# A change to a kernel

A Trainium2 kernel in Tile. Each change is traced through the code before it is run; then its result is given, and at the end why.

## The inputs

From the reference program:

~~~python
D_MODEL = 1024
BATCH = 1
SEQ = 1024
DEPTH = 1
CHUNK = 64
LEFT_CHUNKS = 8
BAND = (LEFT_CHUNKS + 1) * CHUNK
ATT_HEADS = 8
ATT_HEAD_DIM = 64
ATT_WIDTH = ATT_HEADS * ATT_HEAD_DIM
MAX_REL_DIST = 128
SGU_CHUNK = 128
SGU_GROUPS = 4
SGU_WIDTH = 512
SGU_GROUP_DIM = SGU_WIDTH // SGU_GROUPS
N_BRANCHES = 2
IN_WIDTH = 3 * ATT_WIDTH + 2 * SGU_WIDTH + N_BRANCHES * D_MODEL
D_FF = -(-(8 * D_MODEL) // (3 * 256)) * 256
EPS = 1e-6
kernel_name = "hybrid_chunk_attn_sgu_block"
_first_inputs = setup_inputs
_narrow_inputs = setup_inputs
~~~

The reference program's inputs, by name, type and shape:

~~~text
x: float32 [1, 1024, 1024]
norm_mix: float32 [1, 1024]
w_in: float32 [1, 1024, 4608]
att_rel_bias: float32 [1, 8, 257]
sgu_norm_gain: float32 [1, 512]
sgu_norm_bias: float32 [1, 512]
sgu_w: float32 [1, 4, 128, 128]
sgu_b: float32 [1, 4, 128]
w_br_att: float32 [1, 512, 1024]
w_br_sgu: float32 [1, 512, 1024]
b_gate: float32 [1, 2, 1024]
w_out: float32 [1, 1024, 1024]
norm_ffn: float32 [1, 1024]
w_ffn_in: float32 [1, 1024, 5632]
w_ffn_out: float32 [1, 2816, 1024]
norm_final: float32 [1024]
~~~

## The kernel

This version passes the check below. Parts that the changes do not touch are left out, as marked.

~~~python
from contextlib import ExitStack
from itertools import chain
import numpy as np
import concourse.bass as bass
import concourse.tile as tile
from concourse import mybir
from concourse._compat import with_exitstack
from concourse.masks import make_identity
F32 = mybir.dt.float32
F32R = mybir.dt.float32r
AF = mybir.ActivationFunctionType
OP = mybir.AluOpType
P = 128
D = 1024
S = 1024
KB = D // P
HALF = 512
NT = S // P
HEADS = 8
DH = 64
PAIRS = HEADS // 2
BANDT = 5
GROUPS = 4
DFF = 2816
# ... lines 25 to 35 stand in the diff
SUM_AT, SPREAD_AT = 12, 8
EPS = 1e-6
NEG = -1e30
GELU_A = 0.044715
GELU_C = 0.7978845608028654
@with_exitstack
def encoder_block(ctx: ExitStack, tc: tile.TileContext, xT, w_in, w_v, w_vs, w_att, w_sgu, w_out,
                  w_ffn_in, w_ffn_out, rel, sgu_wT, sgu_rows, sgu_b, vecs, out):
    nc = tc.nc
    PSUM = bass.MemoryType.PSUM
    const = ctx.enter_context(tc.tile_pool(name="const", bufs=1))
    slots = ctx.enter_context(tc.tile_pool(name="slots", bufs=36))
    wpool = ctx.enter_context(tc.tile_pool(name="wpool", bufs=2))
    tmps = ctx.enter_context(tc.tile_pool(name="tmps", bufs=4))
    small = ctx.enter_context(tc.tile_pool(name="small", bufs=4))
    dram = ctx.enter_context(tc.tile_pool(name="dram", bufs=1, space=bass.MemoryType.DRAM))
    mixer = ctx.enter_context(ExitStack())
    more = mixer.enter_context(tc.tile_pool(name="more", bufs=4))
    ps_d = ctx.enter_context(tc.tile_pool(name="ps_d", bufs=2, space=PSUM))
    banks = ctx.enter_context(ExitStack())
    ps_w = banks.enter_context(tc.tile_pool(name="ps_w", bufs=1, space=PSUM))
    ctx.enter_context(tc.manual_schedule())
    def slot(name, shape=(P, S), dt=F32, pool=slots):
        return pool.tile(list(shape), dt, name=name, tag="slot")
    def tmp(name):
        return tmps.tile([P, HALF], F32, name=name, tag="tmp")
    halves = (slice(0, HALF), slice(HALF, S))
# ... lines 63 to 68 left out
    def wide_ps(name, tag, shape=(P, S)):
        if psum["wide"] is None:
# ... lines 71 to 73 left out
    def block(name, src, cols, keep=None, lo_engine=None):
        units.append(dict(name=name, src=src, cols=cols, keep=keep, lo_engine=lo_engine))
        return units[-1]
    state = {"dma": 0, "split": 0, "current": None, "due": None}
    def two_slots(name, pool=slots):
        return [slot(f"{name}_{part}", dt=F32R, pool=pool) for part in ("hi", "lo")]
    def hi_lo_slot(name):
        t = slot(name, (P, 2, HALF), F32R)
        return t[:, 0], t[:, 1]
    def weight_parts(name, pool=wpool):
        return [pool.tile([P, D], F32R, name=f"{name}_{part}", tag=part) for part in ("hi", "lo")]
    def dma_to(n):
        while state["dma"] < min(n, len(units)):
            u = units[state["dma"]]
            u["raw"] = wpool.tile([P, u["cols"]], F32, name=u["name"] + "_raw", tag="raw")
            nc.sync.dma_start(u["raw"], u["src"])
            state["dma"] += 1
    def split_unit(step):
        u = units[state["split"]]
        dma_to(state["split"] + 1)
        u["hi"], u["lo"] = (u["keep"] or weight_parts)(u["name"])
        u["hi"], u["lo"] = u["hi"][:, :u["cols"]], u["lo"][:, :u["cols"]]
        for a in range(0, u["cols"], step):
            hi, lo, raw = (u[part][:, a:min(a + step, u["cols"])] for part in ("hi", "lo", "raw"))
            nc.scalar.copy(hi, raw)
            yield 1
            (u["lo_engine"] or nc.gpsimd).tensor_tensor(out=lo, in0=raw, in1=hi.bitcast(F32), op=OP.subtract)
            yield 1
        state["split"] += 1
        state["current"] = None
    def split_to(n):
        while state["split"] < min(n, len(units)):
            drain(state["current"] or split_unit(D))
    def split_some():
        if state["current"] is None and state["split"] < min(state["due"], len(units)):
            state["current"] = split_unit(HALF)
        if state["current"] is not None:
            next(state["current"], 0)
    def split_soon(n):
        if state["due"] is None:
# ... lines 114 to 116 left out
    def begin(u):
        n = units.index(u)
# ... lines 119 to 121 left out
    def split(dst, src, lo_engine=None):
        hi, lo = dst
        nc.scalar.copy(hi, src)
        (lo_engine or nc.gpsimd).tensor_tensor(out=lo, in0=src, in1=hi.bitcast(F32), op=OP.subtract)
    def passes(u, k, rhs):
        hi, lo = rhs
        wh, wl = u["hi"][:, k * P:(k + 1) * P], u["lo"][:, k * P:(k + 1) * P]
        return ((wh, hi), (wh, lo), (wl, hi))
    def half_unit(u, rhs, s, ps):
        kc = len(rhs)
        for k in range(kc):
            for i, (w, x) in enumerate(passes(u, k, rhs[k])):
                nc.tensor.matmul(ps, w, x[:, s], start=k == 0 and i == 0, stop=k == kc - 1 and i == 2)
                yield
    def put_low(low):
        engine, lo, src, hi = low.pop(0)
        engine.tensor_tensor(out=lo, in0=src, in1=hi, op=OP.subtract)
    def multiply(ps, weights, blocks, first):
        wh, wl = weights
        last = len(blocks) - 1
        for k, (hi, lo) in enumerate(blocks):
            ws = slice(k * P, (k + 1) * P)
            for n, (w, x) in enumerate(((wh, hi), (wh, lo), (wl, hi))):
                nc.tensor.matmul(ps, w[:, ws], x, start=first and k == 0 and n == 0, stop=k == last and n == 2,
                                 skip_group_check=True)
    pending = []
    def late_ops(keep, n=None):
        while len(pending) > keep and n != 0:
            if next(pending[0], 0) == 0:
                pending.pop(0)
            elif n is not None:
                n -= 1
    def dense(u, rhs, evac):
        begin(u)
        for half in range(2):
            ps = dense_ps(f"{u['name']}_{half}")
            s = slice(half * HALF, (half + 1) * HALF)
            late_ops(1)
            yield from half_unit(u, rhs, s, ps)
            if half:
                split_soon(units.index(u) + 3)
            ops = evac(half, s, ps)
            if ops is not None:
                pending.append(ops)
    def take(gen, n):
        for _ in range(n):
            if next(gen, 0) == 0:
                return
    def drain(*gens):
        for g in gens:
            for _ in g:
                pass
    qw, kw, uw = {}, {}, {}
    for j in range(PAIRS):
        qw[j] = block(f"wq{j}", w_in[j], D)
        kw[j] = block(f"wk{j}", w_in[4 + j], D)
        if j == 0:
            vw = [block(f"wv{i}", w_v[i], D, keep=two_slots, lo_engine=nc.vector if i >= 2 else None) for i in range(4)]
        for g in {1: (0,), 2: (1,), 3: (2, 3)}.get(j, ()):
            uw[g] = block(f"wu{g}", w_in[8 + g], D)
    gw, bw = [], {}
    for b, wb in enumerate((w_att, w_sgu)):
        for j in range(KB):
            if b == 0 and j < 2:
                gw.append(block(f"wg{j}", w_in[12 + KB * j], D))
            bw[b, j] = block(f"wb{b}_{j}", wb[j], HALF)
            if b == 0 and j == 1:
                vsw = [block(f"wvs{i}", w_vs[i], D, keep=lambda n, i=i: two_slots(n, late if i < 3 else slots)) for i in range(4)]
# ... lines 190 to 198 left out
    def inverse_rms(name, ss, n):
# ... lines 200 to 202 left out
        nc.vector.tensor_scalar(a, ss, 1.0 / D, EPS, op0=OP.mult, op1=OP.add)
        return newton(y, a, t)
    def newton(y, a, t):
# ... lines 206 to 208 left out
        nc.vector.scalar_tensor_tensor(y, t, 1.5, y, op0=OP.add, op1=OP.mult)
        return y
    def sum_features(name, acc, n, tag="v"):
        ps = wide_ps(name, tag, (P, HALF if tag == "v" else S))
        for i in range(n):
            nc.tensor.matmul(ps[:, i:i + 1], acc[:, i * P:(i + 1) * P], ones, start=True, stop=True)
# ... lines 215 to 219 left out
    acc = slot("acc")
    def load_x(k, parts=1):
        x.append(slot(f"x{k}"))
        xg.append((slot(f"xh{k}", dt=F32R), slot(f"xl{k}", dt=F32R)))
        for s in halves if parts == 2 else (slice(0, S),):
            nc.sync.dma_start(x[k][:, s], xT[k * P:(k + 1) * P, s])
            yield 1
            hi, lo = (part[:, s] for part in xg[k])
            nc.scalar.activation(hi, x[k][:, s], AF.Copy, scale=g_mix[:, k:k + 1])
            nc.vector.scalar_tensor_tensor(lo, x[k][:, s], g_mix[:, k:k + 1], hi.bitcast(F32),
                                           op0=OP.mult, op1=OP.subtract)
    def square_x(k):
        q = acc if k == 0 else slot(f"xq{k}")
# ... lines 233 to 236 left out
        if k:
            nc.vector.tensor_tensor(out=acc, in0=acc, in1=q, op=OP.add)
    def load_first(c0, c1):
        s = slice(c0 * P, c1 * P)
        for u in (qw[0], kw[0]):
            if c0 == 0:
                for part in ("raw", "hi", "lo"):
                    u[part] = wpool.tile([P, D], F32 if part == "raw" else F32R, name=u["name"] + part, tag=part)
            nc.sync.dma_start(u["raw"][:, s], u["src"][:, s])
        yield 1
        for u in (qw[0], kw[0]):
            hi, lo, raw = (u[part][:, s] for part in ("hi", "lo", "raw"))
            nc.scalar.copy(hi, raw)
            nc.gpsimd.tensor_tensor(out=lo, in0=raw, in1=hi.bitcast(F32), op=OP.subtract)
# ... lines 251 to 256 left out
    next(first_x)
    next(first_w)
    next(first_x)
    drain(first_w, first_x, load_x(1), load_first(2, 4))
    for k in range(2, KB):
        drain(load_x(k))
        square_x(k - 2)
        if k == 2:
            drain(load_first(4, KB))
            state["dma"] = state["split"] = 2
# ... lines 267 to 272 left out
    for _ in range(WAKE):
        nc.tensor.transpose(awake, ident, ident)
    first = [dense_ps("q0a"), dense_ps("q0b"), *(wide_ps(f"k0{n}", "v", (P, HALF)) for n in "ab")]
    for k in range(KB):
        of_k = [(i, half, n) for i in range(2) for n in range(3) for half in range(2)]
        for i, half, n in of_k if k else sorted(of_k, key=lambda x: x[1]):
            w, b = passes((qw, kw)[i][0], k, xg[k])[n]
            nc.tensor.matmul(first[2 * i + half], w, b[:, halves[half]], start=k == 0 and n == 0,
                             stop=k == KB - 1 and n == 2)
    def project(ps, pieces, t):
        for k in range(KB):
            u, i = pieces[k // 2], k % 2
            wh, wl = (u[part][:, i * HALF:(i + 1) * HALF] for part in ("hi", "lo"))
            hi, lo = (x[:, t * P:(t + 1) * P] for x in xg[k])
            for n, (a, b) in enumerate(((hi, wh), (hi, wl), (lo, wh))):
# ... lines 288 to 291 left out
    v = [slot(f"v{i}", (P, HEADS, 2, DH), F32R) for i in range(NT)]
    rstd = slot("rstd")
    rstd_tok = const.tile([P, NT], F32, name="rstd_tok")
    def head_operands(j):
        return {n: slot(f"{n}{j}", dt=F32R) for n in ("qa", "qb", "ka", "kb")}
    def head_evac(o, a, b, scale=None):
        def evac(half, s, ps):
            t = tmp("qkt")
            if scale is None:
# ... lines 301 to 304 left out
            nc.scalar.copy(o[a][:DH, s], t[:DH])
            yield 1
            nc.scalar.copy(o[b][DH:, s], t[DH:])
            yield 1
            nc.gpsimd.tensor_tensor(out=o[a][DH:, s], in0=t[:DH], in1=o[a][:DH, s].bitcast(F32), op=OP.subtract)
            nc.gpsimd.tensor_tensor(out=o[b][:DH, s], in0=t[DH:], in1=o[b][DH:, s].bitcast(F32), op=OP.subtract)
# ... lines 311 to 325 left out
    for t in range(NT):
# ... lines 327 to 331 left out
        elif t == 1:
# ... lines 333 to 336 left out
            for evac, tiles in ((q_evac(qk[0]), first[:2]), (k_evac(qk[0]), first[2:])):
                for half in range(2):
                    drain(evac(half, halves[half], tiles[half]))
            drain(turn_queries(0, 0))
        drain(matmuls)
# ... lines 342 to 364 left out
    def scores(i):
# ... lines 366 to 372 left out
        parts = 2 if nb == BANDT else 1
# ... lines 374 to 381 left out
        low, tot, inv = (small.tile([P, 1], F32, name=f"{n}{i}", tag=n) for n in ("low", "tot", "inv"))
# ... lines 383 to 403 left out
        hi = pairs[h][:, t % 2]
        lo = apool.tile([P, band], F32R, name=f"ptl{i}", tag="ptl")
# ... lines 406 to 409 left out
    def values(i):
        h, t = steps[i]
        e = live.pop(i)
        hi, lo = e["pt"]
# ... lines 414 to 426 left out
        first = [max(0, t + n - BANDT) for n in range(2)]
# ... lines 428 to 442 left out
    def put_values(i):
# ... lines 444 to 449 left out
        low = apool.tile([P, 2 * P], F32, name=f"low{i}", tag="low", bufs=1)[:DH]
# ... lines 451 to 472 left out
    gu = []
# ... lines 474 to 496 left out
    with tc.tile_pool(name="apool", bufs=2) as apool:
# ... lines 498 to 539 left out
        for s in halves:
            for j in range(PAIRS):
                split([x[:, s] for x in attT[j]], att[j][:, s], nc.gpsimd if j == 2 and s is halves[0] else nc.vector)
            drain(filler)
# ... lines 544 to 547 left out
    late = mixer.enter_context(tc.tile_pool(name="late", bufs=6))
    psum.update(dense=[(ps_d, "dense", 2)] * 2 + [(ps_w, "v", 2)] * 2, n=-1)
    vh = []
    rows = slot("rows", (P, 2, HALF))
# ... lines 552 to 555 left out
    def gate_values():
# ... lines 557 to 564 left out
        def gelu_end(t):
            y = vh[t // 2][:, t % 2]
            drain(rest.pop(t)(y))
# ... lines 568 to 580 left out
        for t in range(NT):
            ps = dense_ps(f"vs{t}")
            drain(project(ps, vsw, t))
# ... lines 584 to 586 left out
            drain(cubic())
# ... lines 588 to 593 left out
            if 2 < t < 5:
                after = units.index(vsw[-1]) + 1
# ... lines 596 to 607 left out
    def mix_positions(g):
        pair = sgu[g] = two_slots(f"sgu{g}")
# ... lines 610 to 612 left out
        for half in range(2):
            s = slice(half * HALF, (half + 1) * HALF)
            m = tmp("mixed")
            nc.vector.tensor_tensor(out=m.rearrange("p (n t) -> p n t", n=4), in0=mp[:, 4 * half:4 * half + 4],
                                    in1=mix[:, 1, g][:, None, :].to_broadcast([P, 4, P]), op=OP.add)
            nc.vector.scalar_tensor_tensor(m, m, 0.5, gu[g][:, s], op0=OP.mult, op1=OP.mult)
            split([d[:, s] for d in pair], m)
# ... lines 620 to 622 left out
    merged = [[None] * KB for _ in range(2)]
    def split_merged(half, js):
        for j in js:
            if merged[half][j - j % 2] is None:
                tiles = [slot(f"merged{part}{half}_{j}", (P, 2, HALF), F32R) for part in ("hi", "lo")]
                for n in range(2):
                    merged[half][j - j % 2 + n] = [t[:, n] for t in tiles]
            nc.scalar.copy(merged[half][j][0], of_branch(0, half, j))
        yield 1
        for j in js:
            hi, lo = merged[half][j]
            nc.vector.tensor_tensor(out=lo, in0=of_branch(0, half, j), in1=hi.bitcast(F32), op=OP.subtract)
    def branch_evac(b, j):
        def evac(half, s, ps):
            if j % 2 == 0:
                branch[b, half].append(slot(f"br{b}_{half}_{j}", (P, 2, HALF)))
            dst = of_branch(b, half, j)
            if j:
                nc.scalar.copy(dst, ps)
            else:
                nc.vector.tensor_tensor(out=dst, in0=ps, in1=early[b][:, s], op=OP.mult)
                if b:
                    sum_ = of_branch(0, half, 0)
                    nc.gpsimd.tensor_tensor(out=sum_, in0=sum_, in1=dst, op=OP.add)
        return evac
    right_m, xn, low_m = {}, [], []
    def at(k, half):
        return xn[k][half] if k == KB - 1 else xn[k][:, halves[half]]
    def put_m(name, k, src, tiles, n, engine=nc.vector):
        hi, lo = (t[:, n] for t in tiles)
        right_m.setdefault(name, []).append((hi, lo))
        nc.scalar.copy(hi, src)
        low_m.append((engine, lo, src, hi.bitcast(F32)))
        if len(low_m) > 1:
            put_low(low_m)
    def minus(dst, a, b):
        nc.vector.tensor_tensor(out=dst, in0=a, in1=b, op=OP.subtract)
    def gate_operands():
        raw, tiles = [], None
        for k in range(KB):
            raw.append(slot(f"xn{k}", pool=late if k < 6 else more))
            nc.sync.dma_start(raw[k], xT[k * P:(k + 1) * P, :])
        def norm(k, s):
            last = k == KB - 1
            dst = tmp("xn7")[:, :] if last and s == halves[1] else raw[k][:, s]
            nc.vector.scalar_tensor_tensor(dst, raw[k][:, s], g_mix[:, k:k + 1], rstd[:, s], op0=OP.mult, op1=OP.mult)
            return dst
        xn.append(norm(0, slice(0, S)))
        yield 1
        for k in range(KB):
            if k + 2 < KB:
                xn.append(norm(k + 1, slice(0, S)))
                yield 1
            elif k + 2 == KB:
                xn.append([norm(k + 1, s) for s in halves])
                yield 1
            name = "b11" if k < 4 else "b21"
            if k % 2 == 0:
                tiles = [slot(f"{name}{x}{k}", (P, 2, HALF), F32R) for x in "hl"]
            put_m(name, k, at(k, 0), tiles, k % 2, nc.gpsimd if k % 2 else nc.vector)
            yield 1
        for k in range(4):
            if k % 2 == 0:
                tiles = [slot(f"t1{x}{k}", (P, 2, HALF), F32R) for x in "hl"]
# ... lines 687 to 689 left out
        put_low(low_m)
# ... lines 691 to 702 left out
    def other_operands_m():
        tiles = []
        for k in range(4):
            tiles.append([slot(f"t23{x}{k}", (P, 2, HALF), F32R, pool=more if k == 0 and x == "h" else slots) for x in "hl"])
# ... lines 707 to 711 left out
        for k in range(4):
            tiles[k] = [slot(f"t4b22{x}{k}", (P, 2, HALF), F32R, pool=more if k == 3 else late) for x in "hl"]
# ... lines 714 to 717 left out
        put_low(low_m)
    for half, s in enumerate(halves):
        gate_of_first(0, s)
    ending = iter(())
    for j in range(KB):
        if j == 1:
            for n, _ in enumerate(dense(gw[1], xg, early_gate(1))):
                if n % 12 == 11:
                    split_to(units.index(vsw[n // 12]) + 1)
        for n, _ in enumerate(dense(bw[0, j], attT, branch_evac(0, j))):
            if n % 4 == 3:
                next(ending, 0)
        if j == 1:
            ending = gate_values()
            next(ending)
# ... lines 733 to 739 left out
    order_m = [(p[0], int(p[1])) for p in "11 12 21 61 51 71 22 41 31 62 13 52 72 23 42 32 63 53 73 33 43".split()]
    order_m += [(p, j) for j in range(4, KB) for p in "1625734"]
    moving = {"1": "b11", "2": "b21", "3": "b22", "4": "t4", "5": "t1", "6": "t2", "7": "t3"}
    bank_of = {"1": ("c1", True), "2": ("c1", False), "5": ("c3", True), "3": ("c3", False),
               "6": ("c2", True), "7": ("c2", False), "4": ("c2", False)}
    raws_m, parts_m, state_m = {}, {}, {"next": 0}
    live_m = {j: {} for j in range(1, KB)}
    def load_gate(b, j, half=None):
        if j < KB:
            src = w_in[12 + KB * b + j]
            if b:
                raws_m[b, j, half] = places[:, half]
                nc.sync.dma_start(raws_m[b, j, half], src[:, halves[half]])
            else:
                t = wpool.tile([P, D], F32, name=f"wg{b}_{j}", tag="raw")
                nc.sync.dma_start(t, src)
                raws_m[b, j, 0], raws_m[b, j, 1] = (t[:, s] for s in halves)
    def prepare_m(n):
        while state_m["next"] < min(n, len(order_m)):
            i = state_m["next"]
            p, j = order_m[i]
            if i % 2 == 0:
                parts_m[i // 2] = weight_parts(f"wm{i}")
            a11, a12, a21, a22 = (raws_m.get((b, j, half)) for b in range(2) for half in range(2))
# ... lines 764 to 766 left out
            if p == "6":
                live_m[j]["s3"] = combine(late.tile([P, HALF], F32, name=f"s3_{j}", tag="s3", bufs=1), OP.subtract, a11, a21)
                combine(a21, OP.add, a21, a22)
                src = combine(a11, OP.subtract, a21, a11)
            elif p == "3":
                src = combine(a12, OP.subtract, a12, a11)
            else:
                src = {"1": a11, "2": a12, "4": a22, "5": a21, "7": live_m.get(j, {}).get("s3")}[p]
            c = slice(i % 2 * HALF, (i % 2 + 1) * HALF)
            split([x[:, c] for x in parts_m[i // 2]], src, nc.vector if p in "67" else None)
            if p == "3":
                load_gate(0, j + 2)
            elif p in "54":
                load_gate(1, j + 1, int(p == "4"))
            state_m["next"] += 1
    def product_m(i):
        p, j = order_m[i]
        e = live_m[j]
        name, first = (f"p{p}", True) if p in "12" else bank_of[p]
        if first:
            e[name] = dense_ps(f"m{name}_{j}")
        multiply(e[name], [x[:, i % 2 * HALF:(i % 2 + 1) * HALF] for x in parts_m[i // 2]], right_m[moving[p]], first)
    def collect_m(i):
# ... lines 790 to 796 left out
        def whole():
            js = {2: (0, 1), 3: (2, 3), 5: (4, 5), 6: (6,), 7: (7,)}.get(j, ())
            if js:
                yield 1
                yield from split_merged(0, js)
                yield 1
                yield from split_merged(1, js)
        if p == "1":
            e["s"] = of_branch(1, j - 1, 0) if j < 3 else late.tile([P, HALF], F32, name=f"p1_{j}", tag="p1", bufs=1)
            nc.scalar.copy(e["s"], e["p1"])
        elif p == "2":
            x = tmp(f"ga{j}")
            op(vector, x, e["p2"], e["s"], OP.add)
# ... lines 810 to 813 left out
        elif p == "6":
            e["g"] = tmp(f"gb{j}")
            op(vector, e["g"], e["c2"], e["s"], OP.add)
        elif p == "5":
            e["m"] = tmp(f"gd{j}")
            op(vector, e["m"], e["c3"], e["s"], OP.add)
        elif p == "7":
            x = e["m"]
            op(vector, x, e["c2"], x, OP.add)
# ... lines 823 to 826 left out
        elif p == "3":
            x = e["g"]
            op(vector, x, e["c3"], x, OP.add)
# ... lines 830 to 833 left out
            yield 1
            op(vector, of_branch(0, 1, j), x, e["m"], OP.add)
        elif p == "4":
            x = tmp(f"gc{j}")
            op(vector, x, e["c2"], e["s"], OP.add)
            yield 1
            gate(1, x, x)
            yield 1
            op(vector, x, x, of_branch(1, 0, j), OP.mult)
            op(vector, of_branch(0, 0, j), x, of_branch(0, 0, j), OP.add)
            yield from whole()
    for j in range(KB):
        for n, _ in enumerate(dense(bw[1, j], sgu, branch_evac(1, j))):
            if n % 6 == 5:
                next(ending, 0)
        if j == KB - 2:
            places = slot("places", (P, 2, HALF), pool=more)
            load_gate(0, 1)
            load_gate(0, 2)
            load_gate(1, 1, 0)
            load_gate(1, 1, 1)
# ... lines 855 to 868 stand in the diff
        prepare_m(i + 3 + (i == 0))
        if (p, j) == ("2", KB - 1):
            load_w(0)
            load_w(1)
        if (p, j) == ("3", KB - 1):
            split_w(0)
        if (p, j) == ("4", KB - 1):
            load_w(2)
            split_w(1)
        product_m(i)
        for g in pending[:]:
            if next(g, 0) == 0:
                pending.remove(g)
        g = collect_m(i)
        if next(g, 0):
            pending.append(g)
        take(ending, (4, 3, 3, 3, 2, 2)[i] if i < 6 else 0)
    while pending:
        for g in pending[:]:
            if next(g, 0) == 0:
                pending.remove(g)
    mixer.close()
    ffn = ctx.enter_context(ExitStack())
    fpool = ffn.enter_context(tc.tile_pool(name="fpool", bufs=2))
    def ftmp(name):
        return fpool.tile([P, HALF], F32, name=name, tag="ftmp", bufs=6)
    h = []
    h_dram = dram.tile([KB, P, S], F32, name="h_dram")
    act_dram = dram.tile([FB, P, S], F32, name="act_dram")
    def add_squares(acc, x, first, engine):
        if first:
            nc.scalar.activation(acc, x, AF.Square)
            return
        q = tmp("sq")[:, :x.shape[1]]
        nc.scalar.activation(q, x, AF.Square)
        engine.tensor_tensor(out=acc, in0=acc, in1=q, op=OP.add)
    def residual(j):
        if j < KB:
            h.append(slot(f"h{j}"))
            nc.sync.dma_start(h[j], xT[j * P:(j + 1) * P, :])
    def operand(name):
        return [[slot(f"{name}{part}{i}", (P, 2, HALF), F32R) for i in range(2)] for part in "hl"]
    def put(name, k, src, lo_engine):
        split([x[k // 2][:, k % 2] for x in right[name]], src, lo_engine)
    right = {}
# ... lines 914 to 920 stand in the diff
        if f + 1 < AHEAD:
            order += [("5", f + 1), ("4", f)]
        elif f + 1 < FB:
            order += [("1", f + 1), ("4", f), ("2", f + 1)]
        else:
            order += [("4", f)]
# ... lines 927 to 934 stand in the diff
        if f < FB:
            load_raw(f, 0)
            load_raw(f, 1)
    def combine(name, op, x, y):
        t = fpool.tile([P, HALF], F32, name=name, tag="sum", bufs=3)
        nc.vector.tensor_tensor(out=t, in0=x, in1=y, op=op)
        return t
    def prepare_to(n):
        while state_f["next"] < min(n, len(order)):
            i = state_f["next"]
# ... lines 945 to 951 stand in the diff
                src = sums["s2"] = combine(f"s2_{f}", OP.subtract, sums["s1"], g0)
            elif p == "3":
                src = combine(f"s4_{f}", OP.subtract, g1, sums["s2"])
            elif p == "7":
# ... lines 956 to 975 stand in the diff
        x = h[j][:, halves[half]]
        if first:
            nc.scalar.activation(acc[half], x, AF.Square)
        else:
            q = tmp("sq")
# ... lines 981 to 987 stand in the diff
            nc.sync.dma_start(h_dram[j], h[j])
    def do_lazy(n):
        for _ in range(min(n, len(lazy))):
            lazy.pop(0)()
    banks_w = {}
    def product_w(j, half, ks=range(KB)):
        if ks[0] == 0:
            banks_w[j, half] = dense_ps(f"wo{j}_{half}")
        for k in ks:
            for n, (w, x) in enumerate(passes(parts_w[j], k, merged[half][k])):
                nc.tensor.matmul(banks_w[j, half], w, x, start=k == 0 and n == 0, stop=k == KB - 1 and n == 2,
                                 skip_group_check=True)
# ... lines 1000 to 1039 stand in the diff
            bc = dense_ps("bc2_0")
# ... lines 1041 to 1050 stand in the diff
        e = live.setdefault(f, {})
        name, first = bank_of[p]
        if first:
            e[name] = dense_ps(f"{name}_{f}")
        multiply(e[name], [x[:, i % 2 * HALF:(i % 2 + 1) * HALF] for x in parts[i // 2]],
                 [[x[k // 2][:, k % 2] for x in right[moving[p]]] for k in range(4)], first)
        if i % 2:
            del parts[i // 2]
    def store_act(f, half, x):
        nc.sync.dma_start(act_dram[f][:, halves[half]], x)
    def collect(i):
        p, f = order[i]
        e = live[f]
        if p == "1":
            if f < 2:
                e["sg"] = [ftmp(f"p1_{f}"), ftmp(f"g0_{f}")]
            else:
                t = slot(f"sg{f}", (P, 2, HALF))
                e["sg"] = [t[:, 0], t[:, 1]]
            nc.scalar.copy(e["sg"][0], e["c1"])
        elif p == "2":
            nc.scalar.activation(e["sg"][1], e["c1"], AF.Silu)
        elif p == "5":
            e["p15"] = ftmp(f"p15_{f}")
            nc.vector.tensor_tensor(out=e["p15"], in0=e["c3"], in1=e["sg"][0], op=OP.add)
        elif p == "6":
            e["g"] = tmp(f"g{f}")
            nc.vector.tensor_tensor(out=e["g"], in0=e["c2"], in1=e["sg"][0], op=OP.add)
        elif p == "3":
            nc.vector.tensor_tensor(out=e["g"], in0=e["c3"], in1=e["g"], op=OP.add)
            nc.scalar.activation(e["g"], e["g"], AF.Silu)
        elif p == "7":
            u = tmp(f"u1_{f}")
            nc.vector.tensor_tensor(out=u, in0=e["c2"], in1=e["p15"], op=OP.add)
            nc.vector.tensor_tensor(out=u, in0=u, in1=e["g"], op=OP.mult)
            store_act(f, 1, u)
        else:
            u = tmp(f"u0_{f}")
            nc.vector.tensor_tensor(out=u, in0=e["c2"], in1=e["sg"][0], op=OP.add)
            nc.vector.tensor_tensor(out=u, in0=u, in1=e["sg"][1], op=OP.mult)
            store_act(f, 0, u)
            del live[f]
    b12, t12, b22 = [], [], []
    def at(tiles, k):
        return tiles[k // 2][:, k % 2]
    def fill(tiles, name):
        tiles.extend(slot(f"{name}{i}", (P, 2, HALF)) for i in range(2))
    def other_operands(bc):
        low = []
# ... lines 1100 to 1106 stand in the diff
        fill(t12, "t12")
        right["t1"] = operand("t1")
        for k in range(4):
            normed(k, halves[1], bc, at(b12, k))
            nc.vector.tensor_tensor(out=at(t12, k), in0=at(b12, k), in1=at(exact, k), op=OP.subtract)
            put_later("t1", k, at(t12, k))
            yield 1
        fill(b22, "b22f")
        right["t2"] = operand("t2")
        for k in range(4):
            normed(4 + k, halves[1], bc, at(b22, k))
            nc.vector.tensor_tensor(out=at(t12, k), in0=at(b22, k), in1=at(t12, k), op=OP.subtract)
            put_later("t2", k, at(t12, k))
            yield 1
        right["b22"] = operand("b22")
        for k in range(4):
            put_later("b22", k, at(b22, k))
            yield 1
        for name, tiles, x, y in (("t3", b12, b22, b12), ("t4", exact[2:], exact[2:], t12)):
            right[name] = operand(name)
            for k in range(4):
                nc.vector.tensor_tensor(out=at(tiles, k), in0=at(x, k), in1=at(y, k), op=OP.subtract)
                put_later(name, k, at(tiles, k))
                yield 1
        put_low(low)
    order_g = [(0, r, p) for p, r in (("1", 0), ("1", 1), ("1", 2), ("2", 0), ("1", 3), ("2", 1), ("2", 2), ("2", 3))]
    order_g += [(c, r, p) for c in range(PARTS) for r in range(4) for p in ("1652734" if c else "65734")]
# ... lines 1134 to 1173 stand in the diff
    for i in range(last_pair - 5):
        prepare_to(i + 4)
# ... lines 1176 to 1191 stand in the diff
    staged, right_g, act = {}, {}, {}
    def stage_act(f):
        staged[f] = slot(f"stage{f}")
        nc.sync.dma_start(staged[f], act_dram[f])
    def operands_g(c):
        low = []
        one, two = ([staged.pop(6 * c + 3 * i + k) for k in range(3)] for i in range(2))
        x = {n: [t[:, halves[h]] for t in ts] for n, ts, h in
             (("b11", one, 0), ("b12", one, 1), ("b21", two, 0), ("b22", two, 1))}
        x.update(t1=x["b11"], t2=x["b11"], t3=x["b12"], t4=x["b21"])
        sums = dict(t1=("b12", "b11"), t2=("b22", "t1"), t3=("b22", "b12"), t4=("b21", "t2"))
        n = 0
        for name in ("b11", "t1", "t2", "b21", "t3", "b22", "t4") if c else ("b11", "b21", "t1", "t2", "t3", "b22", "t4"):
            right_g[c, name] = []
            for k in range(3):
                src = x[name][k]
                if name in sums:
                    y, z = (x[m][k] for m in sums[name])
                    nc.vector.tensor_tensor(out=src, in0=y, in1=z, op=OP.subtract)
                hi, lo = hi_lo_slot(f"{name}_{c}_{k}")
                right_g[c, name].append((hi, lo))
                nc.scalar.copy(hi, src)
                low.append((nc.vector if LOW_G[min(c, 1)][n] else nc.gpsimd, lo, src, hi.bitcast(F32)))
                n += 1
                if len(low) > 1:
                    put_low(low)
                yield 1
        put_low(low)
    parts_g, state_g = {}, {"next": 0}
    def prepare_g(n):
        while state_g["next"] < min(n, len(order_g)):
            i = state_g["next"]
            t = wpool.tile([P, D], F32R, name=f"g{i}", tag=("raw", "raw", "hi", "lo", "hi", "lo")[i % 6])
            nc.sync.dma_start(t[:, :2 * W3].bitcast(F32), g_dram[i])
            parts_g[i] = t[:, :W3], t[:, W3:2 * W3]
            state_g["next"] += 1
    banks_g = {}
    def product_g(i):
        c, r, p = order_g[i]
        name, first = bank_of[p]
        if first:
            banks_g[name, r] = dense_ps(f"{name}_{c}_{r}")
        multiply(banks_g[name, r], parts_g.pop(i), right_g[c, moving[p]], first)
    def collect_g(i):
        c, r, p = order_g[i]
        if p == "1" and c == 0:
            nc.scalar.copy(first_g[:, r], banks_g["c1", r])
            return
        name, row, half = {"1": ("c1", None, None), "2": ("c1", 0, 0), "5": ("c3", 1, 1), "3": ("c3", 0, 1),
                           "6": ("c2", 0, 1), "7": ("c2", 1, 1), "4": ("c2", 1, 0)}[p]
        dst = first_g[:, r] if p == "1" else h[2 * r + row][:, halves[half]]
        nc.vector.tensor_tensor(out=dst, in0=dst, in1=banks_g[name, r], op=OP.add)
        if p == "4" and c == PARTS - 1:
            for row, half in ((0, 1), (1, 1), (1, 0)):
                dst = h[2 * r + row][:, halves[half]]
                nc.gpsimd.tensor_tensor(out=dst, in0=dst, in1=first_g[:, r], op=OP.add)
    def split_act(f):
        act[f] = two_slots(f"act{f}")
        split(act[f], staged.pop(f), nc.vector)
    coming = iter(())
    for i in range(last_pair - 5, len(order)):
# ... lines 1253 to 1255 left out
        if order[i] == ("5", FB - 1):
            coming = operands_g(0)
        prepare_to(i + 5)
        product(i)
        prepare_g({("5", FB - 1): 4, ("3", FB - 1): 6}.get(order[i], 2 if i > last_pair else 0))
        collect(i)
        take(coming, 2 if order[i] in (("5", FB - 1), ("6", FB - 1), ("3", FB - 1)) else 1)
        if order[i] == ("7", FB - 1):
# ... lines 1264 to 1268 left out
    first_g = gpool.tile([P, 4, HALF], F32, name="first_g", tag="first")
    for j in range(0, KB, 2):
        nc.sync.dma_start(h_all[:, j:j + 2], h_dram[j:j + 2].rearrange("k p t -> p k t"))
    later = [i for i in range(8) if order_g[i][2] == "2"]
    for i, (c, r, p) in enumerate(order_g):
# ... lines 1274 to 1282 left out
        if 0 <= f < 6 and 6 * (c + 1) + f < FB:
# ... lines 1284 to 1287 left out
        elif n in (12, 15, 18, 21):
            split_act(6 * PARTS + (n - 12) // 3)
        take(coming, TAKE_G[i] if i < len(TAKE_G) else 1)
        if i == len(order_g) - 4:
            split_to(units.index(fo[0]) + 1)
    act = [act[f] for f in range(6 * PARTS, FB)]
    acc = slot("acc3")
# ... lines 1295 to 1297 left out
    def finish(i):
        a, b = token_parts[i]
        s = slice(a, b)
        n = (b - a) // P
        ps = wide_ps(f"ss3_{i}", "v")
        for t in range(n):
            ts = slice(t * P, (t + 1) * P)
            nc.tensor.matmul(ps[:, t:t + 1], acc[:, s][:, ts], ones, start=True, stop=False)
# ... lines 1306 to 1311 left out
        nc.scalar.copy(rstd, ps)
        yield 1
        for j in range(KB):
# ... lines 1315 to 1317 left out
            if j in (0, 2, 5, 7):
                j0 = {0: 0, 2: 1, 5: 3, 7: 6}[j]
                rows = out[j0 * P:(j + 1) * P, s]
                nc.sync.dma_start(rows.rearrange("(k p) t -> p k t", p=P), h_all[:, j0:j + 1, s])
            yield 1
    end = iter(())
    for i, (a, b) in enumerate(token_parts):
        s = slice(a, b)
        for j in range(KB):
            ps = dense_ps(f"last{i}_{j}")[:, :b - a]
            drain(half_unit(fo[j], act, s, ps))
            if i == 0 and j + 1 < KB:
                begin(fo[j + 1])
            nc.vector.tensor_tensor(out=h[j][:, s], in0=h[j][:, s], in1=ps, op=OP.add)
            if 1 < j:
                nc.vector.tensor_tensor(out=acc[:, s], in0=acc[:, s], in1=squares[i], op=OP.add)
            squares[i] = tmp(f"sq3_{i}_{j}")[:, :b - a] if j else acc[:, s]
            nc.scalar.activation(squares[i], h[j][:, s], AF.Square)
            nc.scalar.activation(h[j][:, s], h[j][:, s], AF.Copy, scale=g_fin[:, j:j + 1])
            if i:
                take(end, {2: 1, 4: 2, 5: 2, 6: 1}.get(j, 0))
        drain(end)
        end = finish(i)
    drain(end)
# ... lines 1342 to 1346 left out
def kernel(**inputs):
    import concourse.bacc as _bacc
    from concourse.bass_utils import run_bass_kernel_spmd as _run
# ... lines 1350 to 1352 left out
    arrays = {
# ... lines 1354 to 1360 left out
        "w_ffn_in": _blocks(a["w_ffn_in"][0]),
# ... lines 1362 to 1373 left out
    out = nc.dram_tensor("out", (D, S), F32, kind="ExternalOutput").ap()
# ... lines 1375 to 1378 left out
~~~

## The check

Each version is built for the chip and then run in the instruction-level simulator with its race detector on. The run must end, and the outputs must be finite and agree with the reference within bounds. A version can fail by a data race, a semaphore race, a deadlock, NaN or inf, wrong values, a read of memory that it has not written, or a refusal by the build. The simulator fills memory that was never written with NaN and refuses most reads of bytes that still belong to an earlier tile. Tile gives a tile its slot at its first write; tiles of one tag take their slots in the order in which the code first writes them, while other ready work may be reordered; a deadlock over slots is found when the kernel is built.

## Change 1, to the kernel above

~~~diff
--- before.py
+++ after.py
@@ -25,11 +25,11 @@
 FB = DFF // P
 PARTS = 3
 LAST = FB - 6 * PARTS
-TAKE_F = (0, 2, 1, 2, 0, 2, 3, 2, 2, 4, 2, 1)
+TAKE_F = (0, 0, 1, 1, 1, 1, 1, 1, 1, 1)
 TAKE_G = (0, 2, 1, 1, 1, 3, 2, 2, 2, 2, 2, 1, 1, 1, 1, 1, 1, 2, 1, 1, 2, 0, 3)
-POOL_LO = (0, 2, 6)
 VECTOR_LO = "1247"
-MAKE_FROM = 18
+MAKE_FROM = 32
+MADE, AHEAD = 4, 6
 LOW_G = ((0, 1, 1, 1, 0, 1, 0, 1, 1, 1, 0, 1, 0, 1, 1, 1, 0, 1, 0, 1, 1), (1, 0, 0, 0, 0, 1, 1, 0, 1, 0, 0, 1, 0, 0, 1, 0, 1, 1, 0, 0, 1))
 SHARES = (((4, 5), (4, 4)), ((4, 3), (4, 4)), ((4, 3), (6, 4)), ((4, 4), (3, 3)))
 WAKE = 18
@@ -855,14 +855,13 @@
             prepare_m(2)
     raws_w, parts_w = {}, {}
     def load_w(j):
-        pool = wpool if j in (0, 2) else fpool if j in (4, 6) else None
-        raws_w[j] = slot(f"wo{j}") if pool is None else pool.tile([P, D], F32, name=f"wo{j}", tag="raw")
+        raws_w[j] = slot(f"wo{j}") if j == 1 else wpool.tile([P, D], F32, name=f"wo{j}", tag="raw")
         nc.sync.dma_start(raws_w[j], w_out[j])
     def split_w(j):
-        hi, lo = two_slots(f"wo_{j}") if j == 0 else weight_parts(f"wo_{j}", fpool if j in (3, 4, 7) else wpool)
+        hi, lo = two_slots(f"wo_{j}") if j in (0, 3, 4, 5) else weight_parts(f"wo_{j}", fpool if j > 5 else wpool)
         parts_w[j] = dict(hi=hi, lo=lo)
-        for n, s in enumerate(halves):
-            split((hi[:, s], lo[:, s]), raws_w[j][:, s], nc.vector if n else None)
+        for s in halves:
+            split((hi[:, s], lo[:, s]), raws_w[j][:, s], nc.vector)
     drain(ending)
     ending = other_operands_m()
     for i, (p, j) in enumerate(order_m):
@@ -914,7 +913,6 @@
     exact = [slot(f"exact{i}", (P, 2, HALF)) for i in range(KB // 2)]
     def normed(k, s, bc, dst):
         nc.vector.scalar_tensor_tensor(dst, h[k][:, s], g_ffn[:, k:k + 1], bc, op0=OP.mult, op1=OP.mult)
-    AHEAD = 4
     order = [("1", 0)] + [x for f in range(1, AHEAD) for x in (("1", f), ("2", f - 1))] + [("2", AHEAD - 1)]
     for f in range(FB):
         order += [("5", f)] * (f == 0 or f >= AHEAD) + [("6", f), ("3", f), ("7", f)]
@@ -927,8 +925,7 @@
     raws, sums, parts, state_f, low_f = {}, {}, {}, {"next": 0}, []
     def load_raw(f, i):
         name = f"f{'gu'[i]}{f}"
-        pool = (fpool, wpool)[i if f < 2 else 1 - f % 2]
-        t = slot(name) if 2 <= f < AHEAD else pool.tile([P, D], F32, name=name, tag="raw")
+        t = (wpool, fpool)[f % 2].tile([P, D], F32, name=name, tag="raw")
         nc.sync.dma_start(t, w_ffn_in[i * FB + f])
         raws.setdefault(f, []).append(t)
     def load_pair(f):
@@ -945,7 +942,16 @@
             p, f = order[i]
             if i % 2 == 0:
                 parts[i // 2] = weight_parts(f"w{i}", (fpool, fpool, wpool, wpool)[i // 2 % 4])
-            (g0, g1), (u0, u1) = ((x[:, :HALF], x[:, HALF:]) for x in (raws[f][0], raws[f][-1]))
+            c = slice(i % 2 * HALF, (i % 2 + 1) * HALF)
+            hi, lo = (x[:, c] for x in parts[i // 2])
+            state_f["next"] += 1
+            if f < MADE:
+                while low_f:
+                    put_low(low_f)
+                for n, part in enumerate((hi, lo)):
+                    nc.sync.dma_start(part.bitcast(F32), f_dram[f, int(p) - 1][:, halves[n]])
+                continue
+            (g0, g1), (u0, u1) = ((x[:, :HALF], x[:, HALF:]) for x in raws[f])
             if p == "5":
                 src = sums["s1"] = combine(f"s1_{f}", OP.add, u0, u1)
             elif p == "6":
@@ -956,20 +962,15 @@
                 src = combine(f"s3_{f}", OP.subtract, g0, u0)
             else:
                 src = {"1": g0, "2": g1, "4": u1}[p]
-            c = slice(i % 2 * HALF, (i % 2 + 1) * HALF)
-            hi, lo = (x[:, c] for x in parts[i // 2])
             nc.scalar.copy(hi, src)
             while low_f:
                 put_low(low_f)
-            if f >= AHEAD and p in VECTOR_LO and i < len(order) - 1:
+            if p in VECTOR_LO and i < len(order) - 1:
                 low_f.append((nc.vector, lo, src, hi.bitcast(F32)))
             else:
                 nc.gpsimd.tensor_tensor(out=lo, in0=src, in1=hi.bitcast(F32), op=OP.subtract)
-            if (p, f) == ("7", 1):
-                load_pair(5)
-            if p == "4" and (f == 1 or f > 3):
-                load_pair(4 if f == 1 else f + 2)
-            state_f["next"] += 1
+            if p == "4":
+                load_pair(f + 2)
     acc = [ftmp("acc0"), ftmp("acc1")]
     lazy = []
     def finish_row(j, half, first=False, last=False):
@@ -981,7 +982,7 @@
             nc.scalar.activation(q, x, AF.Square)
             if last:
                 do_lazy(99)
-            lazy.append(lambda: (nc.vector if last else nc.gpsimd).tensor_tensor(out=acc[half], in0=acc[half], in1=q, op=OP.add))
+            lazy.append(lambda: nc.vector.tensor_tensor(out=acc[half], in0=acc[half], in1=q, op=OP.add))
             if last:
                 do_lazy(99)
         if half:
@@ -1000,40 +1001,70 @@
     def collect_w(j, half):
         dst = h[j][:, halves[half]]
         nc.vector.tensor_tensor(out=dst, in0=dst, in1=banks_w.pop((j, half)), op=OP.add)
-        finish_row(j, half, first=j == 0, last=(j, half) in ((KB - 1, 0), (KB - 2, 1)))
-    load_w(4)
-    load_w(6)
+        finish_row(j, half, first=(j, half) in (order_w[0], order_w[KB]), last=(j, half) in ((KB - 1, 0), order_w[-1]))
     for j in range(KB):
         residual(j)
-        if j == 1:
-            load_w(3)
+    load_w(3)
+    def products_of(name, rows, width, put):
+        late_lo = []
+        def finish_lo():
+            for p, t, src in late_lo:
+                nc.vector.tensor_tensor(out=t[:, width:2 * width], in0=src, in1=t[:, :width].bitcast(F32), op=OP.subtract)
+                put(p, t[:, :2 * width].bitcast(F32))
+            late_lo.clear()
+        yield 1
+        yield 1
+        (a11, a12), (a21, a22) = ((t[:, :width], t[:, width:2 * width]) for t in rows)
+        kept = slot(f"{name}s", (P, 2, HALF))
+        s1, s3 = (kept[:, n, :width] for n in range(2))
+        for p in "1725634":
+            if p == "7":
+                nc.vector.tensor_tensor(out=s3, in0=a11, in1=a21, op=OP.subtract)
+            elif p == "5":
+                nc.vector.tensor_tensor(out=s1, in0=a21, in1=a22, op=OP.add)
+            elif p == "6":
+                nc.vector.tensor_tensor(out=a11, in0=s1, in1=a11, op=OP.subtract)
+            elif p == "3":
+                nc.vector.tensor_tensor(out=a12, in0=a12, in1=a11, op=OP.subtract)
+            src = {"1": a11, "2": a12, "4": a22, "5": s1, "6": a11, "7": s3, "3": a12}[p]
+            t = slot(f"{name}_{p}", dt=F32R)
+            nc.scalar.copy(t[:, :width], src)
+            finish_lo()
+            late_lo.append((p, t, src))
+            yield 1
+        finish_lo()
+        yield 1
+    f_dram = dram.tile([MADE, 7, P, D], F32, name="f_dram")
+    def weights_f():
+        for f in range(MADE):
+            rows = []
+            for i in range(2):
+                t = fpool.tile([P, D], F32, name=f"m{'gu'[i]}{f}", tag="raw")
+                nc.sync.dma_start(t, w_ffn_in[i * FB + f])
+                rows.append(t)
+            yield from products_of(f"fw{f}", rows, HALF,
+                                   lambda p, t: nc.sync.dma_start(f_dram[f, int(p) - 1], t))
     def first_operands(k):
         if k % 4 == 0:
             right[("b11", "b21")[k // 4]] = operand(("b11", "b21")[k // 4])
         blk = exact[k // 2][:, k % 2]
         normed(k, halves[0], bc, blk)
-        put(("b11", "b21")[k // 4], k % 4, blk, nc.gpsimd if k in POOL_LO else nc.vector)
-    order_w = [(0, 0), (1, 0), (0, 1), (1, 1), (2, 0), (2, 1), (3, 0), (3, 1), (4, 0), (5, 0), (6, 0), (7, 0),
-               (4, 1), (7, 1), (5, 1), (6, 1)]
-    ready_w = {0: 2, 3: 3, 5: 4, 6: 5, 7: 6, 8: 7}
+        put(("b11", "b21")[k // 4], k % 4, blk, nc.vector)
+    order_w = [(j, 0) for j in range(KB)] + [(j, 1) for j in (6, 7, 0, 3, 4, 5, 1, 2)]
+    making = weights_f()
     for i, (j, half) in enumerate(order_w):
-        n = i - 12
-        if i in ready_w:
-            split_w(ready_w[i])
-        if i == 1:
-            load_w(5)
-            load_w(7)
+        n = i - KB
+        if i < 6:
+            split_w(i + 2)
+            if i < 4:
+                load_w(i + 4)
         if i == 0:
             for m in range(2):
                 product_w(m, 0, range(KB - 1))
         product_w(j, half, (KB - 1,) if i < 2 else range(KB))
         if i == 9:
-            for f in range(AHEAD):
-                load_raw(f, 0)
             nc.scalar.activation(warm, ones, AF.Silu)
-        if i == 10:
-            load_raw(0, 1)
-            load_raw(1, 1)
+            load_pair(4)
         if n == 0:
             cols = inverse_rms("rms2_0", sum_features("ss2_0", acc[0], 4), 4)
         if n == 1:
@@ -1041,10 +1072,13 @@
             spread(cols, bc, 4)
         collect_w(j, half)
         do_lazy(1)
-        for k in ((), (0, 1), (2, 3, 4), (5, 6, 7))[n] if n >= 0 else ():
+        for k in ((), (0,), (1, 2), (3,), (4, 5), (6,), (7,), ())[n] if n >= 0 else ():
             first_operands(k)
-        if n >= 1:
-            prepare_to((2, 3, 4)[n - 1])
+        take(making, 3)
+        if n == 5:
+            prepare_to(4)
+    drain(making)
+    load_pair(5)
     live = {}
     def product(i):
         p, f = order[i]
@@ -1100,7 +1134,7 @@
         def put_later(name, k, src):
             hi, lo = (x[k // 2][:, k % 2] for x in right[name])
             nc.scalar.copy(hi, src)
-            low.append((nc.vector if k % 2 else nc.gpsimd, lo, src, hi.bitcast(F32)))
+            low.append((nc.vector, lo, src, hi.bitcast(F32)))
             if len(low) > 1:
                 put_low(low)
         fill(b12, "b12")
@@ -1134,40 +1168,13 @@
     W3 = 3 * P
     g_dram = dram.tile([len(order_g), P, 2 * W3], F32, name="g_dram")
     def weights_g():
-        late_lo = []
-        def finish_lo():
-            for n, t, src in late_lo:
-                nc.vector.tensor_tensor(out=t[:, W3:2 * W3], in0=src, in1=t[:, :W3].bitcast(F32), op=OP.subtract)
-                nc.sync.dma_start(g_dram[n], t[:, :2 * W3].bitcast(F32))
-            late_lo.clear()
         for c in range(PARTS):
             for r in range(4):
                 rows = [slot(f"fo{c}_{j}") for j in (2 * r, 2 * r + 1)]
                 for t, j in zip(rows, (2 * r, 2 * r + 1)):
                     nc.sync.dma_start(t[:, :2 * W3], w_ffn_out[j][:, c * 2 * W3:(c + 1) * 2 * W3])
-                yield 1
-                yield 1
-                (a11, a12), (a21, a22) = ((t[:, :W3], t[:, W3:2 * W3]) for t in rows)
-                kept = slot(f"gs{c}_{r}", (P, 2, HALF))
-                s1, s3 = (kept[:, n, :W3] for n in range(2))
-                for p in "1725634":
-                    if p == "7":
-                        nc.vector.tensor_tensor(out=s3, in0=a11, in1=a21, op=OP.subtract)
-                    elif p == "5":
-                        nc.vector.tensor_tensor(out=s1, in0=a21, in1=a22, op=OP.add)
-                    elif p == "6":
-                        nc.vector.tensor_tensor(out=a11, in0=s1, in1=a11, op=OP.subtract)
-                    elif p == "3":
-                        nc.vector.tensor_tensor(out=a12, in0=a12, in1=a11, op=OP.subtract)
-                    src = {"1": a11, "2": a12, "4": a22, "5": s1, "6": a11, "7": s3, "3": a12}[p]
-                    n = order_g.index((c, r, p))
-                    t = slot(f"g{n}", dt=F32R)
-                    nc.scalar.copy(t[:, :W3], src)
-                    finish_lo()
-                    late_lo.append((n, t, src))
-                    yield 1
-                finish_lo()
-                yield 1
+                yield from products_of(f"gw{c}_{r}", rows, W3,
+                                       lambda p, t: nc.sync.dma_start(g_dram[order_g.index((c, r, p))], t))
     others = iter(())
     making = weights_g()
     last_pair = order.index(("4", FB - 2))
@@ -1176,16 +1183,14 @@
         product(i)
         collect(i)
         if i == 0:
-            load_raw(2, 1)
-            load_raw(3, 1)
             cols = inverse_rms("rms2_1", sum_features("ss2_1", acc[1], 4), 4)
-        if i == 1:
+        if i == 2:
             bc = dense_ps("bc2_1")
             spread(cols, bc, 4)
             others = other_operands(bc)
         take(others, TAKE_F[i] if i < len(TAKE_F) else 2)
         if i >= MAKE_FROM:
-            take(making, 1)
+            take(making, 1 + (i % 8 == 0))
     drain(making)
     fo = [block(f"fo{j}", w_ffn_out[j][:, PARTS * 6 * P:], LAST * P, keep=hi_lo_slot,
                 lo_engine=nc.vector if j == 1 else None) for j in range(KB)]
~~~

### Trace

1. The hunks in order.
- Constants: `TAKE_F`, `MAKE_FROM = 32`, new `MADE, AHEAD = 4, 6`; `POOL_LO` goes.
- `load_w`/`split_w`: raws 3 to 7 now go to `wpool` tag "raw"; wo_0, 3, 4, 5 take `two_slots`, 1 and 2 `wpool`, 6 and 7 `fpool`; lows go to VectorE.
- Local `AHEAD` is removed, so `order` is longer before its first "5".
- `load_raw`: pair f goes to `(wpool, fpool)[f % 2]`.
- `prepare_to`: for f < 4 the parts are read by DMA from `f_dram`.
- `finish_row`, `collect_w`: adds on VectorE, new first/last flags.
- `products_of`, `weights_f`, `f_dram`, new `order_w`, new times for `bc2_0` and `first_operands`.
- `put_later`: all lows on VectorE. `weights_g` now uses `products_of`.
- Main loop: `bc2_1` at i == 2, `take(making, 1 + (i % 8 == 0))`.

2. Names. `POOL_LO` had its only printed use in `first_operands`, now gone. `fpool` in `split_w` is evaluated only for j > 5; those calls follow `mixer.close()`. `order_w` is read in `collect_w` only when called, after its assignment. Both lambdas capture f or (c, r) of a generator suspended in `yield from`, and `finish_lo()` runs before it returns, so the index is current.

3. `wo` weights. The mixer loop loads 0 (wpool raw), 1 (slot), 2 (wpool raw) and splits 0 and 1. `load_w(3)` takes wo0's buffer. i=0: `split_w(2)`, `load_w(4)`; i=1: split 3, load 5; i=2: split 4, load 6; i=3: split 5, load 7; i=4, 5: split 6, 7. Row j is split two trips before `product_w(j, 0)`. Each raw reuse follows its reader. wpool hi/lo hold 1 and 2 up to i=15; fpool's hold 6 and 7 up to i=9.

4. Is `f_dram` complete before `prepare_to(4)`? `products_of` yields 2 + 7 + 1 = 10 times, 40 for four f. `take(making, 3)` runs at each i; after i=12 it has made 39 steps, and at i=13 (n=5) it makes the 40th and ends the generator. `prepare_to(4)` comes after that take and reads f_dram[0,0], [1,0], [0,1], [2,0]. Everything is traced as written. The Trainium skill's DMA page says one queue does not order a dependent DMA; a completion wait is needed. `f_dram` is a DRAM tile, whose accesses get their waits from the dependency tracking. Closed.

5. Is the content right? Write: hi in [0:512], lo in [512:1024], 1024 columns of [P, D]. Read: `f_dram[f, int(p) - 1][:, halves[n]]` into hi, then lo. The sequence 1,7,2,5,6,3,4 gives s3 = g0−u0, s1 = u0+u1, a11 = s1−g0, a12 = g1−a11, equal to `prepare_to`'s s3, s1, s2, s4. Does an in-place write kill a pending low's source? At "6" the pending low reads s1; at "3" it reads a11 while a12 is written. The lows for "1" and "2" were finished one product later. Closed. For g, width is 384 and the index is unchanged.

6. "slot" tag, 36 buffers, in `order_w`. merged 16, h 8, wo_0 2 make 26; splits 3, 4, 5 bring 32 by i=3. Making needs `kept` and two t: 35. After i=7 merged half 0 frees 8, leaving 24+3. i=9: exact0 and two b11 tiles, 30. i=10: wo_0 leaves, three more enter, 31. i=11 frees two; i=12 and 13 each free two and add three: 31. It fits.

7. Slots in the main loop. Start: h 8, exact 4, b11 and b21 8 = 20. sg2 to sg5 arrive at i=3, 5, 7, 9. During t2: 14 + b12, t12, t1 (8) + b22f, t2 (6) + sg 4 = 32 before h4 to h7 go. b22 brings 32 again. t3: its second hi tile follows the last read of b22f0, its second lo follows b12_0's; the peak is 30 + 4 = 34. t4 reuses b22f1 and b12_1 likewise. Afterwards 28 operand tiles.

8. `weights_g` from i=32: rows 2, kept 1, t 2, with sg4 and sg5: 28 + 2 + 5 = 35. Later at most two sg live, again 35. Is a third t possible when two takes meet a blocked load? `load_pair(f + 2)` is traced while the "4" low is still in `low_f`, so that DMA waits for a VectorE op issued in the next `prepare_to`. At that trip (three before "4") one sg lives for f ≥ 5; 28 + 1 + 3 + 3 = 35. For f=4 the trip is i=33, a single take. The low itself needs nothing queued behind the load. No cycle.

9. Does making end? i = 32 to 141 gives 110 takes plus 14 extra (32, 40 … 136) = 124, against 12·10 = 120; `drain(making)` follows anyway.

10. Raw pairs. 4 in wpool at i=9, after wo6 and wo7 were split by i=5. 5 in fpool after `drain(making)`, when the m raws are dead. "1",4 is index 7 and "1",5 index 9, prepared in the main loop. "4",4 loads 6 and "4",5 loads 7, same parity and pool; "1",6 is index 41, prepared after "4",4 at 37. The f < MADE `continue` skips `load_pair`, so nothing loads twice. `state_f["next"]` is raised once on both paths, with i already saved.

11. Operands in time. Takes are 8 by i=9, 10 at i=10, 12 at 11, 14, 16, 18, 20, 22 at 16. "5",0 (i=12) needs t1: done at 4. "6",0 (13) needs t2: done at 8. "3",0 (14): b22's last low comes with take 13. "7",0 (15): t3's last low with take 17, have 18. "4",0 (17): the final `put_low` is past take 20, have 22. All hold.

12. ftmp, 6 buffers: acc0, acc1, p1_0, g0_0, p1_1, g0_1; p15_0 and p15_1 use acc's buffers, read by i=0; p15_2 comes after "4",0. Closed. Sums of squares: first are (0,0) and (6,1), last (7,0) and (2,1); acc[0] is complete at i=7 and read at i=8, acc[1] is read in the main loop.

13. PSUM. bc2_0 lives from i=9 to i=14, across five `dense_ps` calls; bc2_1 from i=2 to i=9 across c1_2 to c1_5. Could c1_5 wait for bc2_1? The last normed op is on VectorE and needs no result of product 9, since `collect` of "1" is a ScalarE copy, so there is no cycle. For bc2_0, another buffer of its tag is released by the previous `collect_w`, if slots come from a free pool. The bank list in force here is in left-out lines.

14. Engines: VectorE lows read and write SBUF; DMAs touch DRAM and SBUF. No new tag or larger tile, so SBUF does not grow.

15. No fault was found. The riskiest new access is the `f_dram` read by `prepare_to(4)`, closed by the take that finishes at i=13 and the tracked DRAM tile. What remains is slot pressure at 35 of 36 and the longer life of `bc`, with its bank list unseen. A pass is forecast.

Verdict before the run: it passes the check (chance of passing: 80 in 100).

### Result

The version passed the check.

## Why change 1 passed

A near version read memory that it had not written, or went out of bounds:

~~~text
RuntimeError: Attempt to read data for sbuf tensor w10_lo_6525 (id: 1001) accessed memory that's potentially conflicting with
  - w2_lo_6379 (line 84, id: 975)
~~~

From that version to this one:

~~~diff
--- before.py
+++ after.py
@@ -947,4 +947,6 @@
             state_f["next"] += 1
             if f < MADE:
+                while low_f:
+                    put_low(low_f)
                 for n, part in enumerate((hi, lo)):
                     nc.sync.dma_start(part.bitcast(F32), f_dram[f, int(p) - 1][:, halves[n]])
~~~

The passage most easily broken is the new early `continue` in `prepare_to`. Positions 9, 10 and 11 of `order` are ("1", 5), ("2", 4) and ("2", 5). With `MADE` at 4 they are still split on chip, and "2" is in `VECTOR_LO`, so the low of position 11 only enters `low_f`. Positions 12 to 30 all have f below `MADE` and leave by `continue`.

The added `while low_f:` / `put_low(low_f)` in that branch issues this low when position 12 is prepared, by `prepare_to(13)` at i=9. `product(11)` follows two trips later.

Without it, the next flush is at position 31, ("5", 4), long after `product(11)`. Pair 5 is named `w10`, and `(fpool, fpool, wpool, wpool)[i // 2 % 4]` puts it in `fpool`. The `fpool` lows run w0, w2, w8, w10 over two buffers, so w10's takes w2's. That matches the message: `w10_lo` is read over bytes of `w2_lo`. Its column half for position 11 had not been written.

The rule is in the code and the message: a deferred write must be issued before its reader. Before the change every position passed the flush, which protected it.

The trace in hindsight. The forecast was right, but no step tested the deciding line, the flush before `continue`. Step 8 touches `low_f` only for `load_pair`, and step 15 names the `f_dram` read as riskiest.

Step 8 is false in "For f=4 the trip is i=33": ("4", 4) is position 37, prepared by `prepare_to(38)` at i=34, still a single take. With sg4 and sg5 live, a third t there would make 28 + 2 + 3 + 3 = 36, which fits exactly.

Step 11 is false in "needs t1: done at 4": its last low comes with take 5; 12 takes precede `product(12)`. It is false in the same way in "needs t2: done at 8": that last low comes with take 9; 14 takes precede `product(13)`.

Step 13 leaves the bank list to left-out lines. The pass settles slot pressure and the longer life of `bc`.

To carry over. When a loop that defers a write to its next trip gains an early `continue`, check that the skipping path still issues the deferred write before the product that reads it, at the last deferring position before a run of skipping ones.
